# A change to a kernel

A Trainium2 kernel in raw Bass. Each change is traced through the code before it is run; then its result is given, and at the end why.

## The inputs

From the reference program:

~~~python
D_MODEL = 1024
BATCH = 1
SEQ = 512
DEPTH = 1
RET_HEADS = D_MODEL // 256
RET_QK_DIM = D_MODEL
RET_V_DIM = 2 * D_MODEL
RET_HEAD_QK = RET_QK_DIM // RET_HEADS
RET_HEAD_V = RET_V_DIM // RET_HEADS
RET_CHUNK = 128
ROPE_BASE = 10000.0
GN_EPS = 1e-5
CONV_DIM = D_MODEL
CONV_WIDTH = 31
LN_EPS = 1e-5
RMS_EPS = 1e-6
IN_SPLITS = (RET_QK_DIM, RET_QK_DIM, RET_V_DIM, RET_V_DIM, CONV_DIM, CONV_DIM, CONV_DIM, D_MODEL, D_MODEL)
IN_WIDTH = sum(IN_SPLITS)
MEM_LEN = 256
EPS = 1e-6
HEAD_DIM = 64
ATTN_WIDTH = D_MODEL // 2
ATTN_Q_HEADS = ATTN_WIDTH // HEAD_DIM
ATTN_KV_HEADS = 2
ATTN_REP = ATTN_Q_HEADS // ATTN_KV_HEADS
KV_WIDTH = ATTN_KV_HEADS * HEAD_DIM
WINDOW = 128
ATTN_BLOCK = 128
SGU_WIDTH = D_MODEL - ATTN_WIDTH
SGU_GROUP_DIM = 64
SGU_GROUPS = SGU_WIDTH // SGU_GROUP_DIM
SGU_CHUNK = 128
IN_WIDTH_2 = ATTN_WIDTH + 2 * KV_WIDTH + 2 * SGU_WIDTH
X_HEADS = 4
X_HEAD_DIM = D_MODEL // X_HEADS
N_GROUPS = 4
EXPERTS_PER_GROUP = 8
TOP_K = 2
MOE_BLOCK = 256
def setup_inputs(seed=0):
    out = dict(first_inputs(seed))
    for name, value in second_inputs(seed + 1).items():
        if name != "x":
            out[name + "_2"] = value
    return out
def setup_inputs(seed=0):
    import zlib
    import numpy as np
    out = dict(_drawn_inputs(seed))
    spreads = {}
    factors = {'conv_b': 4.25,
     'conv_ln_g': 4.19,
     'conv_ln_b': 8.0,
     'post_norm_g': 3.744,
     'q_norm_2': 2.953,
     'attn_sinks_2': 4.419,
     'sgu_norm_2': 4.14,
     'out_norm_sgu_2': 2.86,
     'norm_cross_2': 6.414,
     'norm_mem_2': 5.247,
     'cq_norm_2': 5.503,
     'ck_norm_2': 5.935,
     'norm_ffn_2': 8.0}
    for name, (base, spread) in spreads.items():
        noise = np.random.default_rng([zlib.crc32(name.encode()), seed]).standard_normal(out[name].shape)
        drawn = base * np.exp(spread * noise) if base else spread * noise
        out[name] = __import__('jax').numpy.asarray(drawn.astype(out[name].dtype))
    for name, factor in factors.items():
        out[name] = (out[name] * factor).astype(out[name].dtype)
    return out
~~~

## The kernel

This version passes the check below. Parts that the changes do not touch are left out, as marked.

~~~python
from contextlib import ExitStack
import concourse.bass as bass
import numpy as np
from concourse import mybir
P = 128
S = 512
D = 1024
MT = S // P
KT = D // P
HEADS, HQK, HV = 4, 256, 512
TAPS = 31
WIN_COLS = (1024, 1024, 2048, 2048, 1024, 1024, 1024, 1024, 1024)
# ... lines 13 to 22 left out
NEG = -1e30
# ... lines 24 to 33 left out
def const_table():
# ... lines 35 to 38 left out
    first = np.where(np.arange(2 * P)[None, :] >= P, band, NEG)
    parts = [
# ... lines 41 to 67 left out
class Stage:
# ... lines 69 to 72 left out
    def place(self, k):
        return self.places[k]
    def before(self, k, i=0):
        b = self.places[k]
        return i * self.per[b] + (self.base[b] + self.places[:k].count(b))
def stages(n, plan):
    base, out = [0] * n, {}
    for name, uses, steps in plan:
        out[name] = st = Stage(base, uses)
        base = [b + steps * p for b, p in zip(base, st.per)]
# ... lines 83 to 85 left out
        self.eng, self.sem, self.base, self.count = eng, sem, 0, 0
# ... lines 87 to 89 left out
    def wait(self, but=0):
        self.eng.wait_ge(self.sem, self.base + (self.count - but))
# ... lines 92 to 97 left out
def from_bank(first, uses):
    return [(first + k) % 8 for k in range(uses)]
GROUP_A, GROUP_B = (1, 2, 5, 6), (0, 3, 4, 7)
CONV_BANKS, TAP_BANKS = (1, 2, 3, 5, 6, 0), (4, 7)
def head_groups(h):
    return (GROUP_A, GROUP_B) if h % 2 else (GROUP_B, GROUP_A)
def head_banks(h):
    first, second = head_groups(h)
    ln = [("ln", (0, 3), 1)] if h == 0 else []
    qk = [(f"hq{h + 1}", first, 1)] if h < HEADS - 1 else []
    return [(f"hv{h}", first, 1), *ln, (f"hz{h}", second, 1), (f"hs{h}", first, 1), (f"ho{h}", second, 1), *qk,
            (f"ht{h}", second, 1)]
MEMORY = (("xv", 0), ("xk", 0), ("xk", 1), ("xv_rest", 0))
def attention_banks(n):
    more = n < MT - 1
    return [*([(f"scores{n + 1}", (0, 1, 2, 3), 1)] if more else []), (f"weights{n}", (4, 5, 2, 3), 1), (f"attn{n + 1}", (4,), 1)]
BANK_PLAN = [
    ("columns", 1, 1), ("hT", KT, 1), ("mod", (1,), 1), ("conv", [CONV_BANKS[(k + 1) % 6] for k in range(5 * KT)], 1), ("hq0", GROUP_A, 1),
    *[stage for h in range(HEADS) for stage in head_banks(h)],
    *[(f"mix{n}", GROUP_A + GROUP_B, 1) for n in range(2)], ("mix2", GROUP_A, 1), ("gate", GROUP_B[2:], 1), ("mix2b", GROUP_B, 1),
    ("out", GROUP_A + GROUP_B, 1),
    ("h2T", KT, 1), ("in2", 16, 1), ("qkT", (0, 1, 2, 3, 0), 1), ("memT", (1, 2, 3, 0), 1), ("attn0", 4, 1), ("sguw", (4, 5), 1),
    ("sgu", (4, 5, 2, 3), 1), *[(f"mem{j}", (6, 7), 1) for j in range(4)], *[stage for n in range(MT) for stage in attention_banks(n)],
# ... lines 121 to 126 left out
CHUNK_PLAN = [
    ("ada", 4, 1), ("conv", [(k + 1) % 3 for k in range(3 * KT)], 1), ("hq0", (1,), 1), *[(f"head{h}", (2, 0, 1), 1) for h in range(HEADS - 1)],
    (f"head{HEADS - 1}", (2, 0), 1),
    ("mix", (1, 2, 0), 1), ("gate", (1, 2), 1), ("mix_rest", (0, 1, 2), 1), ("out", 2, 1), ("in2", (2, 0, 1, 0), 1),
# ... lines 131 to 134 left out
def dense_pieces():
    first, chunk_of, ends = {}, [], {}
    def stage(name, per_chunk, last):
        first[name] = len(chunk_of)
        for j, n in enumerate(per_chunk):
            use = ("mix_rest", j - 3) if name == "mix" and j >= 3 else (name, j)
            chunk_of.extend((*use, k, k == n - 1) for k in range(n))
        ends.update({first[name] + p: fill for p, fill in last.items()})
    stage("conv", (2, 2, 1) * KT, {n: ("conv", n) for n in range(5 * KT)})
    stage("hq0", (4,), {3: ("hq0", 3)})
# ... lines 145 to 155 left out
        stage(name, (4, 4), {3: (name, 3), 7: (name, 7)})
    used = [sum(1 for p in range(g % 4, g + 1, 4) if p not in ends) for g in range(len(chunk_of))]
# ... lines 158 to 163 stand in the diff
BLOCK2_COLS = 5
def build(nc, a, out):
    banks, chunks = stages(8, BANK_PLAN), stages(3, CHUNK_PLAN)
    ctx = ExitStack()
    with ctx:
        def sb(name, shape, dt=F32):
            return ctx.enter_context(nc.sbuf_tensor(name, shape, dt))
        def sem(name):
            return ctx.enter_context(nc.semaphore(name))
        ring = sb("ring", [P, 3, 4096])
# ... lines 174 to 180 left out
        parts = sb("parts", [P, 4, 2, 1024], F32R)
        fifth_part = act_parts[:, 2048:4096].rearrange("p (h n) -> p h n", h=2)
        def piece_parts(n):
            return parts[:, (n - 2) % 5] if (n - 2) % 5 < 4 else fifth_part
        small = sb("small", [P, 512])
        arena = sb("arena", [P, ARENA])
        def cst(name, parts=P):
            lo, hi = CONSTS[name]
            return const[0:parts, lo:hi]
        ident = cst("ident")
# ... lines 191 to 215 left out
        h0 = carve([MT, D])
        x0T = carve([KT, S])
        ada_sum = carve([8, S])
# ... lines 219 to 315 left out
        odd_w = [carve([4096], at=ARENA - MT * D), ring[:, 0, :], carve([4096], at=ARENA - 2 * MT * D)]
# ... lines 317 to 329 left out
        bank_filled = [sem(f"bank{b}_filled") for b in range(8)]
        bank_drained = [sem(f"bank{b}_drained") for b in range(8)]
        weights_landed = [sem(f"weights{s}_landed") for s in range(3)]
        weights_used = [sem(f"weights{s}_used") for s in range(3)]
        const_in, cols_in, x_in, c_in, pos_in, rows_in = (sem(n) for n in (
            "const_in", "cols_in", "x_in", "c_in", "pos_in", "rows_in"))
        ada_ready, mod_ready, h0_ready = sem("ada_sums_ready"), sem("mod_ready"), sem("h0_ready")
# ... lines 337 to 343 left out
        dense_hi = sem("dense_hi_ready")
# ... lines 345 to 347 left out
        qk_ready, v_ready, z_ready = (sem(n) for n in ("qk_ready", "v_ready", "z_ready"))
        decayed_ready, var_ready, std_ready, ret_ready, retT_ready = (sem(n) for n in (
            "decayed_ready", "var_ready", "std_ready", "ret_ready", "retT_ready"))
        gates_stored, gates_in, gates_used, merged_ready = (sem(n) for n in (
            "gates_stored", "gates_in", "gates_used", "merged_ready"))
        ms_ready, rms_ready, x_ready = (sem(n) for n in ("ms_ready", "rms_ready", "x_ready"))
        x_rms_ready, in2_r_ready = sem("x_rms_ready"), sem("in2_r_ready")
        x_back, gains_in, x_tile_ready = sem("x_back"), sem("gains_in"), sem("x_tile_ready")
        row_ready, in2_ready, qk2_ready, qkT_ready = (sem(n) for n in (
            "rows_ready", "in2_ready", "qk2_ready", "qkT_ready"))
        smax_ready, p_ready, pT_ready = (sem(n) for n in ("smax_ready", "p_ready", "pT_ready"))
        sguw_in, sguwT_ready, vc_ready, actT_ready = (sem(n) for n in (
            "sguw_in", "sguwT_ready", "vc_ready", "actT_ready"))
# ... lines 361 to 372 left out
        half_landed = [sem(f"expert_half{n}_landed") for n in range(6)]
        piece_hi = sem("piece_hi_ready")
        piece_split = [sem(f"piece{n}_split") for n in range(12)]
        piece_used = [sem(f"parts{n}_used") for n in range(4)]
        up_used, down_used, up_low_ready = sem("up_pieces_used"), sem("down_pieces_used"), sem("up_low_rows_ready")
        xg_rows_ready, w1_half_used = sem("xg_rows_ready"), sem("w1_half_used")
# ... lines 379 to 385 stand in the diff
        bn6, mv, st_std = mini(96, 24), mini(120, 8), mini(128, 4)
        gn_r = mini(132, 4)
        mx, nmx, den = mini(136, 32), mini(168, 32), mini(200, 32)
# ... lines 389 to 398 left out
        c_col = mini(480, 8)
        e_one = mini(488, 4)
        mod_shift, mod_scale = mini(492, 8), mini(500, 8)
# ... lines 402 to 411 left out
        w_ada = a["w_ada"][0].rearrange("(p t) n -> p t n", t=KT)
        def piece_released(eng, g):
            if g in PIECE_FILLS:
                stage, k = PIECE_FILLS[g]
                eng.wait_ge(bank_filled[banks[stage].place(k)], banks[stage].before(k) + 1)
# ... lines 417 to 420 left out
        def _(sp):
            def chunk(stage, j, halves, i=0):
                st = chunks[stage]
                s, n = st.place(j), st.before(j, i)
                if not (isinstance(n, int) and n == 0):
                    sp.wait_ge(weights_used[s], n)
                for dst, src in halves(ring[:, s, :]):
                    sp.dma_start(dst, src).then_inc(weights_landed[s], 16)
            def pair(r, src):
                k, n = src.shape[1], src.shape[2]
                v = r[:, 0:k * n].rearrange("p (k n) -> p k n", k=k)
                return [(v[:, 0:k // 2, :], src[:, 0:k // 2, :]), (v[:, k // 2:k, :], src[:, k // 2:k, :])]
# ... lines 433 to 436 left out
            sp.dma_start(c_col, a["c"][0].rearrange("(p t) -> p t", t=KT)).then_inc(c_in, 16)
            sp.dma_start(const[:, :], a["const"]).then_inc(const_in, 16)
# ... lines 439 to 452 stand in the diff
                chunk("conv", 3 * t, lambda r: both(r, columns(OFF_UV), columns(OFF_UG)))
                chunk("conv", 3 * t + 1, lambda r: both(r, columns(OFF_GA), columns(OFF_GB)))
                chunk("conv", 3 * t + 2, lambda r: pair(r, columns(OFF_ZC)))
# ... lines 456 to 461 left out
            head_qk("hq0", 0, 0)
            for h in range(HEADS):
                chunk(f"head{h}", 0, lambda r: pair(r, w_in[:, :, OFF_V + h * HV:OFF_V + (h + 1) * HV]))
                chunk(f"head{h}", 1, lambda r: pair(r, w_in[:, :, OFF_Z + h * HV:OFF_Z + (h + 1) * HV]))
# ... lines 466 to 471 left out
            def mix_chunk(j):
                src = (w_ret[:, 0:KT], w_ret[:, KT:], w_conv)[j // 2]
                stage, use = ("mix", j) if j < 3 else ("mix_rest", j - 3)
                chunk(stage, use, lambda r: pair(r, src[:, :, j % 2 * 512:(j % 2 + 1) * 512]))
# ... lines 476 to 484 left out
            ada("gate", 0, 4)
            ada("gate", 1, 5)
            for j in (3, 4, 5):
                mix_chunk(j)
            sp.wait_ge(actT_ready, 3 * KT)
# ... lines 490 to 505 left out
            sp.wait_ge(actT_ready, 6 * KT)
            for dst, v in ((qn_row, "q_norm_2"), (kn_row, "k_norm_2"), (sgun_row, "sgu_norm_2"), (sink_row, "attn_sinks_2")):
                sp.dma_start(dst, row(a[v]).partition_broadcast(P)).then_inc(gains_in, 16)
            sp.wait_ge(weights_used[2], chunks["moe"].before(2))
# ... lines 510 to 514 left out
            sp.wait_ge(actT_ready, 7 * KT)
            for dst, v in ((cqn_row, "cq_norm_2"), (ckn_row, "ck_norm_2")):
                sp.dma_start(dst, row(a[v]).partition_broadcast(P)).then_inc(mem_in, 16)
# ... lines 518 to 520 left out
            def expert_weights(j, expert, odd, landed=None, used=None):
                place, src = expert_place(j, odd), experts_w[j][bass.ds(expert, 1)].rearrange("o p n -> p (o n)")
                for n in range(2):
                    dst, half = place[:, n * 2048:(n + 1) * 2048], src[:, n * 2048:(n + 1) * 2048]
                    if used is not None:
                        sp.wait_ge(half_landed[2 * j + n], landed)
# ... lines 527 to 532 left out
                    sp.dma_start(dst, half).then_inc(half_landed[2 * j + n], 16)
            def ring_free(k):
                sp.wait_ge(weights_used[k], chunks["moe"].before(k))
# ... lines 536 to 538 left out
            sp.wait_ge(actT_ready, 9 * KT)
# ... lines 540 to 556 left out
            for m in range(MT):
                sp.wait_ge(bank_filled[banks["route"].place(m)], banks["route"].before(m) + 1)
# ... lines 559 to 582 left out
        def _(pe):
            def landed(stage, j, i=0):
                st = chunks[stage]
                pe.wait_ge(weights_landed[st.place(j)], (st.before(j, i) + 1) * 32)
                return ring[:, st.place(j), :]
            def bank(stage, k, i=0):
                st = banks[stage]
                n = st.before(k, i)
                if not (isinstance(n, int) and n == 0):
                    pe.wait_ge(bank_drained[st.place(k)], n)
                return ps[:, st.place(k), :]
            def filled(stage, k, last):
                last.then_inc(bank_filled[banks[stage].place(k)], 1)
            def product(o, lhs, rhs):
                for k, (l, r) in enumerate(zip(lhs, rhs)):
                    mm = pe.matmul(o, l, r, start=(k == 0), stop=(k == len(lhs) - 1))
                return mm
            def turn(stage, k, pieces, n=P, i=0):
                o = bank(stage, k, i)
                pe.nop().then_inc(settled, 1)
                for q, piece in enumerate(pieces):
                    rows = piece.shape[0]
                    f = int(np.prod(piece.shape[1:]))
                    mm = pe.transpose(o[0:f, q * n:q * n + rows], piece, ident[0:rows, 0:rows])
                filled(stage, k, mm)
            def project(stage, srcT, mtiles, widths, rows_wait=None):
                k = 0
                for j, n in enumerate(widths):
                    r = landed(stage, j)
                    w = r[:, 0:KT * n].rearrange("p (k n) -> p k n", k=KT)
                    for m in range(mtiles):
# ... lines 614 to 616 left out
                        mm.then_inc(bank_filled[banks[stage].place(k)], 1)
# ... lines 618 to 624 left out
            def split(g):
                pe.wait_ge(dense_split, g + 1)
                return parts[:, g % 4]
            def piece_done(g, last):
                if g not in PIECE_FILLS:
                    last.then_inc(piece_used[g % 4], 1)
            def split_project(stage, widths, g, first_bank=0, ready=None, beside=None):
                k = first_bank
                for n in widths:
                    ks = 1024 // n
                    for q in range(KT // ks):
                        w = split(g).rearrange("p h (k n) -> p h k n", k=ks)
                        for m in range(MT):
                            o = bank(stage, k + m) if q == 0 else ps[:, banks[stage].place(k + m), :]
                            for c in range(ks):
                                t = q * ks + c
                                if ready is not None and k == first_bank and m == 0:
                                    pe.wait_ge(actT_ready, ready + t + 1)
                                mm = split_product(o[:, 0:n], hi_lo(actT[:, :, t, m * P:(m + 1) * P]),
                                                   hi_lo(w[:, :, c, :]), t == 0, t == KT - 1)
                            if q == KT // ks - 1:
                                filled(stage, k + m, mm)
# ... lines 647 to 653 left out
            nrow = ROWS
            o = bank("columns", 0)
# ... lines 656 to 684 stand in the diff
                    mm = conv_step(o, w, t)
                filled("conv", n, mm)
            def four_tiles(outs, k0, g, ready=None):
                for q in range(4):
                    w = split(g + q).rearrange("p h (k n) -> p h k n", k=2)
                    for k in range(4):
                        o = ps[:, banks[outs].place(k0 + k), :] if q else bank(outs, k0 + k)
                        for c in range(2):
                            if ready is not None and k == 0:
                                pe.wait_ge(actT_ready, ready + 2 * q + c + 1)
                            mm = split_product(o, hi_lo(w[:, :, c, k * P:(k + 1) * P]), hi_lo(actT[:, :, 2 * q + c, :]),
                                               q == 0 and c == 0, q == 3 and c == 1)
                        if q == 3:
                            filled(outs, k0 + k, mm)
                    piece_done(g + q, mm)
            def head_out(h):
                pe.wait_ge(qk_ready, (h + 1) * 4)
                for j in range(MT):
                    o = bank(f"hs{h}", j)[:, 0:S - j * P]
                    filled(f"hs{h}", j, product(o, [qk_rot[:, 2 + c, j * P:(j + 1) * P] for c in range(2)],
                                                [qk_rot[:, c, j * P:S] for c in range(2)]))
                pe.wait_ge(v_ready, (h + 1) * MT)
                for m in range(MT):
                    pe.wait_ge(decayed_ready, h * MT + m + 1)
                    filled(f"ho{h}", m, product(bank(f"ho{h}", m),
                                                [decayed[:, j, m * P:(m + 1) * P] for j in range(m + 1)],
                                                [v_tok[:, j, :] for j in range(m + 1)]))
            def feature_mean(k):
                pe.wait_ge(ln_sum_ready, k + 1)
                filled("ln", k, product(bank("ln", k), [cst("mean")], [conv_sum]))
            def turn_head(h):
                pe.wait_ge(ret_ready, (h + 1) * MT)
                for e in range(4):
                    turn(f"ht{h}", e, [z_tok[:, m, e * P:(e + 1) * P] for m in range(MT)])
            four_tiles("hq0", 0, PIECE["hq0"])
# ... lines 720 to 916 left out
            def up(stage, b, odd, i=0):
                st = banks[stage]
# ... lines 919 to 925 left out
                pe.wait_ge(bank_drained[st.place(0)], st.before(0, i))
                for n in range(2, 8):
# ... lines 928 to 931 left out
                    for c in range(2):
# ... lines 933 to 937 left out
                        else:
                            rows = xgT[:, t].rearrange("p h s -> p (h s)")
# ... lines 940 to 947 left out
            def down(c):
                st = banks["moe"]
                ys = [bank("moe", 4 + g, c) for g in range(2)]
                pe.wait_ge(bank_drained[st.place(3)], st.before(3, c))
                for n in range(4):
                    pe.wait_ge(piece_split[8 + n], c + 1)
                    w = piece_parts(8 + n)
                    for g in range(2):
                        rows = hidT[:, n].rearrange("p h s -> p (h s)")
# ... lines 957 to 966 left out
            pe.wait_ge(block_w_ready, 1)
# ... lines 968 to 979 left out
            pe.wait_ge(bank_drained[banks["moe"].place(3)], banks["moe"].before(3, steps))
            for g in range(2):
                for n in range(4):
                    if g == 0:
                        pe.wait_ge(piece_split[8 + n], steps + 1)
                    w, rows = piece_parts(8 + n), hidT[:, n].rearrange("p h s -> p (h s)")
# ... lines 986 to 989 left out
        def _(act):
            own = Chain(act, act_own)
            def full(stage, k, i=0):
                st = banks[stage]
                act.wait_ge(bank_filled[st.place(k)], st.before(k, i) + 1)
                return ps[:, st.place(k), :]
            def drained(stage, k, ins):
                ins.then_inc(bank_drained[banks[stage].place(k)], 1)
            def release(stage, j):
                act.nop().then_inc(weights_used[chunks[stage].place(j)], 1)
            split_to = [0]
            def ahead(upto):
                for g in range(split_to[0], upto):
                    stage, j, k, _ = PIECE_CHUNK[g]
                    st = chunks[stage]
                    if k == 0:
                        act.wait_ge(weights_landed[st.place(j)], (st.before(j) + 1) * 32)
                    if g >= 4:
                        piece_released(act, g - 4)
                    act.copy(parts[:, g % 4, 0, :], ring[:, st.place(j), k * 1024:(k + 1) * 1024]).then_inc(dense_hi, 1)
                split_to[0] = max(upto, split_to[0])
            sets = [0]
            def roots(src, dst, eps_col, scale=1.0):
                sets[0] += 1
                act.wait_ge(ms_ready, sets[0])
                act.activation(dst, src, ACT.Sqrt, bias=eps[:, eps_col:eps_col + 1], scale=scale).then_inc(rms_ready, 1)
# ... lines 1016 to 1032 left out
            for m in range(MT):
                own(act.activation(h0[:, m, :], x0[:, m, :], ACT.Square, accum_out=st_ms[:, m:m + 1]))
# ... lines 1035 to 1037 left out
            act.wait_ge(ms_ready, sets[0])
            for m in range(MT):
                act.activation(h0[:, m, :], x0[:, m, :], ACT.Copy, scale=st_r[:, m:m + 1]).then_inc(h0_ready, 1)
# ... lines 1041 to 1054 left out
            for t in range(KT):
                own(act.copy(x0T[:, t, :], full("hT", t)))
                own.wait()
                drained("hT", t, act.nop())
# ... lines 1059 to 1064 stand in the diff
            act.wait_ge(angles_ready, 1)
            own(act.activation(sinT, angle, ACT.Sin))
            own(act.activation(cosT, turns, ACT.Sin))
# ... lines 1068 to 1070 left out
            for i in range(KT):
                n = p = 5 * i
                ahead(n + 5)
                if i:
                    act.wait_ge(apad_ready, i)
                o = full("conv", p + 1)
# ... lines 1077 to 1079 left out
                drained("conv", p + 1, act.nop())
                ahead(n + 6)
                act.wait_ge(gates_stored, (i + 1) * 16)
                for g in range(2):
                    own(act.activation(sig_g[:, g, :], full("conv", p + 2 + g), ACT.Sigmoid))
                    own.wait()
                    drained("conv", p + 2 + g, act.nop())
                    ahead(n + 7 + g)
# ... lines 1088 to 1093 left out
                act.activation(sig_z, full("conv", p + 4), ACT.Sigmoid).then_inc(sig_z_ready, 1)
                ahead(n + 9)
# ... lines 1096 to 1152 left out
            for n in range(3):
# ... lines 1154 to 1156 left out
                for q in range(4):
                    ahead(g + 8 * n + 9 + q)
                    src = (retT[:, KT:, :], conv_backT, mergedT)[n]
# ... lines 1160 to 1191 left out
            for k, m in enumerate(OUT_TILES):
                out_squares(MT + k, st_ms[:, m:m + 1])
                act.activation(st_rms[:, m:m + 1], st_ms[:, m:m + 1], ACT.Sqrt, bias=st_ms[:, 12 + m:13 + m],
                               scale=1.0 / D).then_inc(rms_ready, 1)
# ... lines 1196 to 1212 left out
            for k in range(16):
# ... lines 1214 to 1218 left out
                dst, n = ((q_tok, 512), (kv_tok, 256), (u_tok, 512), (g_tok, 512))[j]
# ... lines 1220 to 1228 left out
            def memory(j):
                stage, half = MEMORY[j]
                half = 1 if stage == "xv_rest" else half
                for m in range(MM):
                    dst = (xk_tok if stage == "xk" else xv_tok)[:, m, half * 512:(half + 1) * 512]
# ... lines 1234 to 1316 left out
            def row_root(m):
# ... lines 1318 to 1320 left out
                act.activation(st_rms[:, m:m + 1], st_ms[:, m:m + 1], ACT.Sqrt, bias=eps[:, 0:1], scale=1.0 / D).then_inc(rms_ready, 1)
# ... lines 1322 to 1330 left out
            def high(n, block, odd, used=None, ends=None):
# ... lines 1332 to 1336 left out
                src = expert_place(n // 4, odd)
                act.copy(piece_parts(n)[:, 0, :], src[:, n % 4 * 1024:(n % 4 + 1) * 1024]).then_inc(piece_hi, 1)
# ... lines 1339 to 1356 left out
            def gate(stage, i=0):
# ... lines 1358 to 1399 left out
        def _(dve):
            own = Chain(dve, dve_own)
            def full(stage, k, i=0):
                st = banks[stage]
                dve.wait_ge(bank_filled[st.place(k)], st.before(k, i) + 1)
                return ps[:, st.place(k), :]
            def drained(stage, k, ins):
                ins.then_inc(bank_drained[banks[stage].place(k)], 1)
            def mean_squares(srcs, dst, junk, ready_n=None):
# ... lines 1409 to 1412 left out
                dve.nop().then_inc(ms_ready, 1)
# ... lines 1414 to 1419 left out
            def reciprocals(lo, hi):
                sets[0] += 1
                dve.wait_ge(rms_ready, sets[0])
                own(dve.reciprocal(st_r[:, lo:hi], st_rms[:, lo:hi]))
                own.wait()
            def low_T(stage, n, col):
                for t in range(KT):
# ... lines 1427 to 1436 left out
                    dve.nop().then_inc(actT_ready, 1)
            for n, v in enumerate((RMS_EPS, GN_EPS, LN_EPS)):
                own(dve.memset(eps[:, n:n + 1], v))
            own.wait()
            dve.nop().then_inc(ms_ready, 1)
# ... lines 1442 to 1445 left out
            own(dve.tensor_scalar(angle, angle, cst("freq"), None, ALU.mult))
# ... lines 1447 to 1450 left out
            own(dve.tensor_scalar(turns, turns, magic, None, ALU.subtract))
# ... lines 1452 to 1465 left out
            dve.nop().then_inc(angles_ready, 1)
            dve.wait_ge(c_in, 16)
# ... lines 1468 to 1476 stand in the diff
                        own.wait(1)
# ... lines 1478 to 1484 stand in the diff
                dve.nop().then_inc(ada_ready, 1)
            for g in range(4):
                weigh_rows("ada", g, ada_sum[:, 2 * g:2 * g + 2, :])
                if g == 0:
                    reciprocals(0, MT)
                    dve.nop().then_inc(ms_ready, 1)
                    o = full("columns", 0)
                    own(dve.tensor_copy(cols[:, :, :], o[:, 0:KT * ROWS].rearrange("p (t r) -> p t r", t=KT)))
# ... lines 1493 to 1506 stand in the diff
            own.wait()
            own(dve.scalar_tensor_tensor(out=mod_scale, in0=mod_scale, scalar=1.0, in1=cols[:, :, ROWS - 3],
                                         op0=ALU.add, op1=ALU.mult))
# ... lines 1510 to 1515 stand in the diff
                                      ALU.mult, ALU.add))
                own.wait()
                own(dve.tensor_tensor(actT[:, 1, t, :], x0T[:, t, :], actT[:, 0, t, :].bitcast(F32), ALU.subtract))
                own.wait()
                dve.nop().then_inc(actT_ready, 1)
# ... lines 1521 to 1523 left out
            for i in range(KT):
                p = 5 * i
                o = full("conv", p)
# ... lines 1527 to 1531 left out
                drained("conv", p, dve.nop())
# ... lines 1533 to 1548 left out
                own(dve.tensor_tensor(zconvT[:, i, :], full("conv", p + 4), sig_z, ALU.mult))
                own.wait()
                drained("conv", p + 4, dve.nop())
# ... lines 1552 to 1601 left out
            def low_rows(n, srcs):
                for t, v in srcs:
# ... lines 1604 to 1606 left out
                    dve.nop().then_inc(actT_ready, 1)
# ... lines 1608 to 1676 left out
            for n in range(3):
# ... lines 1678 to 1685 left out
                if n == 0:
                    for g in range(2):
                        weigh_rows("gate", g, gate_sum[:, 2 * g:2 * g + 2, :])
                if n == 1:
                    for g in range(2):
                        own(dve.tensor_tensor(gate_post[:, g * 512:(g + 1) * 512], full("gate", g),
                                              post_g[:, g * 512:(g + 1) * 512], ALU.mult))
                        own.wait()
                        drained("gate", g, dve.nop())
            dve.wait_ge(x_back, 32)
            for k, m in enumerate(OUT_TILES):
                reciprocals(m, m + 1)
                for half, use in enumerate((m, MT + k)):
                    lo = half * 512
                    own(dve.scalar_tensor_tensor(out=y_tok[:, m, lo:lo + 512], in0=full("out", use), scalar=st_r[:, m:m + 1],
                                                 in1=gate_post[:, lo:lo + 512], op0=ALU.mult, op1=ALU.mult))
                own.wait()
                for use in (m, MT + k):
                    drained("out", use, dve.nop())
                dve.tensor_tensor(x[:, m, :], x[:, m, :] if m else x0_early, y_tok[:, m, :], ALU.add).then_inc(row_ready, 1)
            dve.nop().then_inc(x_ready, 1)
            low_T("h2T", 6, TAPS + 3)
            dve.wait_ge(x_rms_ready, MT)
            own(dve.reciprocal(in2_r, st_rms[:, MT:2 * MT]))
            own.wait()
            dve.nop().then_inc(in2_r_ready, 1)
# ... lines 1712 to 1716 left out
            dve.nop().then_inc(ms_ready, 1)
# ... lines 1718 to 1740 left out
            dve.nop().then_inc(ms_ready, 1)
# ... lines 1742 to 1770 left out
            def columns(v, n):
                lo = 16 * (n % 2)
                return v[:, lo:lo + AH], v[:, lo + AH:lo + 2 * AH]
            def window_max(n):
                mask = cst("band" if n else "first").unsqueeze(1).to_broadcast([P, 2, 2 * P])
                st = s_tok[n % 2]
# ... lines 1777 to 1805 left out
            for n in range(MT):
                if n < MT - 1:
                    window_max(n + 1)
                total, inv = columns(den, n)[0], columns(mx, n)[1]
                dve.wait_ge(sink_exp, n + 1)
                dve.wait_ge(p_ready, AH * (n + 1))
                own(dve.tensor_tensor(total, total, columns(nmx, n)[1], ALU.add))
# ... lines 1813 to 1829 left out
            dve.nop().then_inc(ms_ready, 1)
# ... lines 1831 to 1834 left out
            def add_out(stage, tile_done=None):
                for k in range(8):
                    v = x[:, k % MT, (k // MT) * 512:(k // MT + 1) * 512]
                    o = full(stage, k)
                    own(dve.tensor_tensor(v, o, v, ALU.add))
                    own.wait()
                    drained(stage, k, dve.nop())
                    if tile_done is not None and k >= MT:
                        dve.nop().then_inc(tile_done, 1)
                dve.nop().then_inc(x_ready, 1)
            dve.wait_ge(mem_in, 48)
            own(dve.scalar_tensor_tensor(out=ckn_row, in0=cqn_row, scalar=XD ** -0.5, in1=ckn_row, op0=ALU.mult, op1=ALU.mult))
            dve.wait_ge(xkv_ready, 6)
            for m in range(MM):
                head_squares(xk_tok[:, m, :], XH, XD, st_ms[:, XH * m:XH * (m + 1)], x_sq)
            dve.nop().then_inc(ms_ready, 1)
# ... lines 1851 to 1876 left out
            dve.nop().then_inc(ms_ready, 1)
# ... lines 1878 to 1976 left out
            own(dve.tensor_tensor_scan(incl, cst("ones")[:, 0:EXPERTS], nblk, float(EXPERTS), ALU.mult, ALU.add))
# ... lines 1978 to 2027 left out
            def low(n, done, odd):
                src = expert_place(n // 4, odd)
                dve.wait_ge(piece_hi, done + 1)
                dve.tensor_tensor(piece_parts(n)[:, 1, :], src[:, n % 4 * 1024:(n % 4 + 1) * 1024],
                                  piece_parts(n)[:, 0, :].bitcast(F32), ALU.subtract).then_inc(piece_split[n], 1)
# ... lines 2033 to 2046 left out
            dve.nop().then_inc(block_w_ready, 1)
# ... lines 2048 to 2050 left out
            def rest(stage, k, dst, i=0):
                o = full(stage, k, i).rearrange("p (t n) -> p t n", t=KT)
                drained(stage, k, dve.tensor_tensor(dst[:, :, 1, :], o, dst[:, :, 0, :].bitcast(F32), ALU.subtract))
            def low_hidden(stage, c, i=0):
                dve.wait_ge(hidT_hi, c + 1)
                o = full(stage, 3, i)[:, 0:4 * SLOTS].rearrange("p (t n) -> p t n", t=4)
                drained(stage, 3, dve.tensor_tensor(hidT[:, :, 1, :], o, hidT[:, :, 0, :].bitcast(F32), ALU.subtract))
# ... lines 2058 to 2070 left out
            def hidden(stage, b, i=0):
# ... lines 2072 to 2075 left out
                st = banks[stage]
                dve.wait_ge(bank_drained[st.place(1)], st.before(1, i) + 1)
# ... lines 2078 to 2085 left out
            rest("moe0", 0, xgT)
# ... lines 2087 to 2116 left out
                low(n, steps * 10 + (n - 2), 1)
            add_rows(steps, by_half=True)
# ... lines 2119 to 2125 stand in the diff
                    st = chunks[stage]
                    pool.wait_ge(dense_hi, g + 1)
                    pool.tensor_tensor(parts[:, g % 4, 1, :], ring[:, st.place(j), k * 1024:(k + 1) * 1024],
                                       parts[:, g % 4, 0, :].bitcast(F32), ALU.subtract).then_inc(dense_split, 1)
                    if last:
                        pool.wait_ge(dense_split, g + 1)
                        pool.nop().then_inc(weights_used[st.place(j)], 1)
                split_to[0] = upto
            def taps(i, lo, hi):
# ... lines 2135 to 2139 left out
                if hi == POOL_TAPS:
                    own.wait()
# ... lines 2142 to 2148 stand in the diff
                taps(i, 2, 5)
                lows(5 * i + 8)
# ... lines 2151 to 2153 left out
            for lo, hi in ((0, 2), (2, 4), (4, KT)):
                pool.wait_ge(memT_hi, hi)
                pool.tensor_tensor(actT[:, 1, lo:hi, 0:MEM], memT[:, lo:hi, :], actT[:, 0, lo:hi, 0:MEM].bitcast(F32),
                                   ALU.subtract).then_inc(memT_ready, hi - lo)
                if hi == 4:
                    lows(PIECE["xv"] + 3)
            lows(len(PIECE_CHUNK))
# ... lines 2161 to 2171 left out
            def add_to_out(c):
                pool.wait_ge(y_sum_ready, c + 1)
                pool.tensor_copy(idx_out[:, :], slot_tok[:, bass.ds(c, 1)]).then_inc(idx_out_ready, 1)
                pool.wait_ge(idx_out_ready, c + 1)
# ... lines 2176 to 2181 left out
            def turned(stage, i=0):
                st = banks[stage]
                pool.wait_ge(bank_filled[st.place(0)], st.before(0, i))
# ... lines 2185 to 2217 left out
~~~

## The check

Each version is built for the chip and then run in the instruction-level simulator with its race detector on. The run must end, and the outputs must be finite and agree with the reference within bounds. A version can fail by a data race, a semaphore race, a deadlock, NaN or inf, wrong values, a read of memory that it has not written, or a refusal by the build. The simulator fills memory that was never written with NaN and refuses most reads of bytes that still belong to an earlier tile.

## Change 1, to the kernel above

~~~diff
--- before.py
+++ after.py
@@ -158,6 +158,7 @@
     return first, chunk_of, ends, used
 PIECE, PIECE_CHUNK, PIECE_FILLS, PIECE_USES = dense_pieces()
 POOL_TAPS = 9
+ADA_ROWS = 6
 ROWS = TAPS + 3 + 5 + 3
 FFN_COL = TAPS + 7
 LOGITS = 8 + EXPERTS
@@ -379,7 +380,7 @@
         dense_split = sem("dense_pieces_split")
         pool_own, actT_hi, h3T_ready = sem("pool_own"), sem("actT_hi_ready"), sem("h3T_ready")
         conv_stored, conv_back = sem("conv_stored"), sem("conv_back")
-        block_w_ready, slot_w_ready, idx_out_ready = sem("block_w_ready"), sem("slot_w_ready"), sem("idx_out_ready")
+        block_w_ready, ada_half_landed, idx_out_ready = sem("block_w_ready"), sem("ada_half_landed"), sem("idx_out_ready")
         settled = sem("settled")
         out_done = sem("out_done")
         st_ms, st_rms, st_r = mini(0, 32), mini(32, 32), mini(64, 32)
@@ -439,14 +440,22 @@
             sp.dma_start(x0, x_v).then_inc(x_in, 16)
             def ada(stage, j, g):
                 chunk(stage, j, lambda r: pair(r, w_ada[:, :, g * 512:(g + 1) * 512]))
+            def ada_halves(j):
+                st = chunks["ada"]
+                s, n = st.place(j), st.before(j)
+                if n:
+                    sp.wait_ge(weights_used[s], n)
+                (dst, src), rest = pair(ring[:, s, :], w_ada[:, :, j * 512:(j + 1) * 512])
+                sp.dma_start(dst, src).then_inc(ada_half_landed, 16)
+                sp.dma_start(*rest).then_inc(weights_landed[s], 16)
             sp.wait_ge(const_in, 16)
-            ada("ada", 0, 0)
+            ada_halves(0)
             sp.wait_ge(x_in, 16)
-            ada("ada", 1, 1)
+            ada_halves(1)
             sp.wait_ge(weights_landed[0], 32)
-            ada("ada", 2, 2)
+            ada_halves(2)
             sp.wait_ge(weights_landed[1], 32)
-            ada("ada", 3, 3)
+            ada_halves(3)
             for t in range(KT):
                 def columns(off):
                     return w_in[:, :, off + t * P:off + (t + 1) * P]
@@ -656,29 +665,43 @@
             for t in range(KT):
                 pe.transpose(o[:, t * nrow:(t + 1) * nrow], colrows[:, t * P:(t + 1) * P], ident[0:nrow, 0:nrow])
             filled("columns", 0, pe.transpose(o[:, KT * nrow:KT * nrow + 8], sgub_rows[:, :], ident[0:8, 0:8]))
-            pe.wait_ge(h0_ready, MT)
-            for t in range(KT):
-                turn("hT", t, [h0[:, m, t * P:(t + 1) * P] for m in range(MT)])
-            o = bank("mod", 0)
-            for g in range(4):
+            mod = bank("mod", 0)
+            def mod_columns(g):
+                place = chunks["ada"].place(g)
+                w = landed("ada", g).rearrange("p (k n) -> p k n", k=KT)
+                for c in range(4):
+                    for t in range(ADA_ROWS, KT):
+                        mm = pe.matmul(mod[:, 4 * g + c:4 * g + c + 1], w[:, t, c * P:(c + 1) * P], c_col[:, t:t + 1],
+                                       start=t == ADA_ROWS, stop=False)
+                mm.then_inc(weights_used[place], 1)
                 pe.wait_ge(ada_ready, g + 1)
                 n = 2 if g < 3 else 1
                 for c in range(4):
-                    mm = product(o[:, 4 * g + c:4 * g + c + 1], [ada_sum[:, 2 * g + q, c * P:(c + 1) * P] for q in range(n)],
-                                 [cst("ones")[:, 0:1]] * n)
-            filled("mod", 0, mm)
+                    for q in range(n):
+                        mm = pe.matmul(mod[:, 4 * g + c:4 * g + c + 1], ada_sum[:, 2 * g + q, c * P:(c + 1) * P], cst("ones")[:, 0:1],
+                                       start=False, stop=q == n - 1)
+                return mm
+            mod_columns(0)
+            mod_columns(1)
+            pe.wait_ge(h0_ready, MT)
+            for t in range(KT):
+                if t == KT // 2:
+                    mod_columns(2)
+                turn("hT", t, [h0[:, m, t * P:(t + 1) * P] for m in range(MT)])
+            filled("mod", 0, mod_columns(3))
             def conv_weights(n):
                 return split(n).rearrange("p h (k n) -> p h k n", k=KT)
             def conv_step(o, w, t):
                 return split_product(o, hi_lo(w[:, :, t, :]), hi_lo(actT[:, :, t, :]), t == 0, t == KT - 1)
-            first = [(bank("conv", n), conv_weights(n)) for n in range(2)]
-            for t in range(KT):
-                pe.wait_ge(actT_ready, t + 1)
-                for n, (o, w) in enumerate(first):
-                    mm = conv_step(o, w, t)
-                    if t == KT - 1:
-                        filled("conv", n, mm)
-            for n in range(2, 5 * KT):
+            first = [bank("conv", n) for n in range(3)]
+            for ts, units in (((0, 1), (0, 1)), ((0, 1), (2,)), (range(2, KT), (0, 1, 2))):
+                for t in ts:
+                    pe.wait_ge(actT_ready, t + 1)
+                    for n in units:
+                        mm = conv_step(first[n], conv_weights(n), t)
+                        if t == KT - 1:
+                            filled("conv", n, mm)
+            for n in range(3, 5 * KT):
                 w = conv_weights(n)
                 o = bank("conv", n)
                 for t in range(KT):
@@ -1059,6 +1082,8 @@
             ahead(2)
             act.wait_ge(mod_ready, 1)
             for t in range(KT):
+                if t == 2:
+                    ahead(3)
                 act.activation(actT[:, 0, t, :], x0T[:, t, :], ACT.Identity, bias=mod_shift[:, t:t + 1],
                                scale=mod_scale[:, t:t + 1]).then_inc(actT_hi, 1)
             ahead(4)
@@ -1468,9 +1493,14 @@
             def weigh_rows(stage, j, dst):
                 st = chunks[stage]
                 s = st.place(j)
-                dve.wait_ge(weights_landed[s], (st.before(j) + 1) * 32)
+                rows = ADA_ROWS if stage == "ada" else KT
+                if stage == "ada":
+                    dve.wait_ge(ada_half_landed, (j + 1) * 16)
+                    dve.nop().then_inc(weights_landed[s], 16)
                 w = ring[:, s, :].rearrange("p (k n) -> p k n", k=KT)
-                for t in range(KT):
+                for t in range(rows):
+                    if t == (KT // 2 if stage == "ada" else 0):
+                        dve.wait_ge(weights_landed[s], (st.before(j) + 1) * 32)
                     if t < 2:
                         own(dve.tensor_scalar(dst[:, t, :], w[:, t, :], c_col[:, t:t + 1], None, ALU.mult))
                     else:
@@ -1478,7 +1508,8 @@
                         own(dve.scalar_tensor_tensor(out=dst[:, t % 2, :], in0=w[:, t, :], scalar=c_col[:, t:t + 1],
                                                      in1=dst[:, t % 2, :], op0=ALU.mult, op1=ALU.add))
                 own.wait()
-                dve.nop().then_inc(weights_used[s], 1)
+                if stage == "gate":
+                    dve.nop().then_inc(weights_used[s], 1)
                 if stage == "ada" and j == 3:
                     own(dve.tensor_tensor(dst[:, 0, :], dst[:, 0, :], dst[:, 1, :], ALU.add))
                     own.wait()
@@ -1493,14 +1524,6 @@
                     own(dve.tensor_copy(sgub[:, :], o[:, KT * ROWS:KT * ROWS + 8]))
                     own.wait()
                     drained("columns", 0, dve.nop())
-            for g in range(2):
-                stage, j, k, last = PIECE_CHUNK[g]
-                s = chunks[stage].place(j)
-                dve.wait_ge(dense_hi, g + 1)
-                dve.tensor_tensor(parts[:, g, 1, :], ring[:, s, k * 1024:(k + 1) * 1024],
-                                  parts[:, g, 0, :].bitcast(F32), ALU.subtract).then_inc(dense_split, 1)
-            dve.wait_ge(dense_split, 2)
-            dve.nop().then_inc(weights_used[s], 1)
             o = full("mod", 0)
             own(dve.tensor_tensor(mod_shift, o[:, 0:KT], cols[:, :, ROWS - 2], ALU.add))
             own(dve.tensor_tensor(mod_scale, o[:, KT:2 * KT], cols[:, :, ROWS - 1], ALU.add))
@@ -1510,6 +1533,9 @@
             own.wait()
             drained("mod", 0, dve.nop())
             dve.nop().then_inc(mod_ready, 1)
+            dve.wait_ge(dense_hi, 1)
+            dve.tensor_tensor(parts[:, 0, 1, :], ring[:, chunks["conv"].place(0), 0:1024], parts[:, 0, 0, :].bitcast(F32),
+                              ALU.subtract).then_inc(dense_split, 1)
             for t in range(KT):
                 dve.wait_ge(actT_hi, t + 1)
                 own(dve.tensor_scalar(x0T[:, t, :], x0T[:, t, :], mod_scale[:, t:t + 1], mod_shift[:, t:t + 1],
@@ -2119,7 +2145,7 @@
         @block.gpsimd
         def _(pool):
             own = Chain(pool, pool_own)
-            split_to = [2]
+            split_to = [1]
             def lows(upto):
                 for g in range(split_to[0], upto):
                     stage, j, k, last = PIECE_CHUNK[g]
@@ -2142,7 +2168,7 @@
                     own(pool.tensor_tensor(products[:, 0, :], products[:, 0, :], products[:, 1, :], ALU.add))
                     own.wait()
                     pool.nop().then_inc(pool_taps_ready, 1)
-            pool.wait_ge(dense_split, 2)
+            pool.wait_ge(dense_split, 1)
             lows(4)
             for i in range(KT):
                 lows(5 * i + 7)
~~~

### Trace

1. Hunks in order.
- H1: `ADA_ROWS = 6`.
- H2: semaphore name `slot_w_ready` becomes `ada_half_landed`.
- H3 (SP): `ada_halves(j)` sends the first half of ring slot s to `ada_half_landed` and the second to `weights_landed[s]`.
- H4 (PE): `mod = bank("mod", 0)` moves above the hT turns. `mod_columns(g)` reads ring rows 6 and 7 and `ada_sum`, increments `weights_used`, and uses new start flags. The first conv loop takes three units.
- H5 (ACT): `ahead(3)` inside the actT loop at t == 2.
- H6 (DVE): `weigh_rows` covers rows 0..5 for ada, adds 16 to `weights_landed[s]`, and drops the `weights_used` increment for ada.
- H7: the DVE loop for pieces 0 and 1 is removed.
- H8: DVE splits piece 0 after `mod_ready`.
- H9, H10 (Pool): `split_to = [1]`, wait `dense_split` 1.

2. H1, names and space. No buffer grows, and the semaphore count is unchanged. No printed line uses `slot_w_ready`; uses in left-out lines cannot be seen. c_col columns 6 and 7 are [128, 1] moving operands, and ring rows are SBUF stationary operands of 128 columns. Both suit the tensor engine.

3. H3, slot counts. The plan has `("ada", 4, 1)` over three slots. Slots 0, 1, 2, 0 fit the waits on `weights_landed[0]` and `[1]`. `before(3)` is 1, so use 3 waits `weights_used[0]` >= 1. For use 0, landed[0] reaches 32 from 16 by the second-half DMA and 16 by the DVE nop. Use 3 brings it to 64, and both parts are required. The totals agree with `landed` on PE.

4. H3, is the shared half semaphore safe? SP issues half 0 after `const_in`, then half 1 after `x_in`. Neither wait covers the landing of half 0. DVE waits `ada_half_landed` >= 16 for j = 0. The Trainium skill's DMA page says that two DMAs in flight on one semaphore can fill a count together, since completion is not FIFO per queue. Some engines of half 1 may therefore supply part of the 16 while half 0 is incomplete. This is a possible semaphore race, dependent on timing or on how the detector treats one queue.

5. H4, bank allocation. What does the moved `bank("mod", 0)` wait for? The helper is `n = st.before(k, i)`, then `pe.wait_ge(bank_drained[st.place(k)], n)` when n is not 0. The plan, which the diff does not change, begins `("columns", 1, 1), ("hT", KT, 1), ("mod", (1,), 1)`. `stages` adds each stage's uses to `base` before the next stage. The int form of uses is resolved in left-out `Stage` lines. `from_bank` and the ada slots indicate consecutive places, so the eight hT uses over eight banks take each bank once, bank 1 among them. With columns in bank 0, base[1] at "mod" is 1. Had columns started elsewhere, the eight hT uses would still contribute one for bank 1.

6. Who raises `bank_drained[1]` to that value? The hT use in bank 1 is drained by ACT: `own(act.copy(x0T[:, t, :], full("hT", t)))`, then `drained("hT", t, act.nop())`. `full` needs `bank_filled[1]`, which PE raises in `turn("hT", t, ...)`. Before the change the turns stood ahead of `o = bank("mod", 0)`, so the count could arrive. Now PE meets the wait first, and the turns come after `mod_columns(0)` and `mod_columns(1)` in the same instruction stream.

7. By hand: PE fills "columns" and issues the wait `bank_drained[1]` >= 1 with the value at 0. The columns drain from DVE goes to its own bank and cannot supply the hT release. ACT prepares h0 and then stands at `full("hT", 0)`. DVE runs `weigh_rows` for 0, 1 and 2. Its j = 3 call needs ada use 3, for which SP waits `weights_used[0]` >= 1. That increment is now on PE's `mm.then_inc(weights_used[place], 1)`, behind the stuck wait. PE, ACT, SP and DVE all stop. The cycle is closed on every schedule.

8. H4, the ring release, supposing PE went on. For slot 1, PE increments `weights_used[1]` after rows 6 and 7, before `pe.wait_ge(ada_ready, g + 1)`. SP then issues conv use 0 into slot 1, columns 0..2047, on `weights_used[1]` >= 1. DVE may still be reading rows 0..3 of that slot, since its increment was removed. Slot 0 for ada 3 is safer: SP waits `weights_landed[1]` >= 32, which includes the DVE nop issued after `own.wait()` of j = 0. The slot 1 overwrite is a data race, but it lies beyond the hang.

9. H4, accumulation bits. For g = 0 the c loop starts columns 0, 1, 2, 3 with `start=t == ADA_ROWS`. The Trainium skill's PSUM page says that a first matmul clears the written bits of the whole 2 KiB bank in the quadrants it writes. After c = 3 only column 3 keeps its bit. The later `start=False` product from `ada_sum` overwrites columns 0..2, losing rows 6 and 7. On a chip the mod values would be wrong, again only after the hang. With mod held open across the turns, bank 1 would also receive an hT tile.

10. H4, conv order: units 0 and 1 run t = 0, 1; unit 2 then catches up; all three take t = 2..7. They sit in banks 2, 3 and 5, so their open groups share no bank. `conv_weights(n)` waits `dense_split` n + 1 each time, and unit 2 needs 3.

11. H5 to H10: ACT has issued actT tiles 0 and 1 before `ahead(3)`, so PE's first unit work is not held by it. Conv use 1 needs `weights_used[2]`, which `mod_columns(2)` gives. DVE raises `dense_split` to 1, Pool waits for 1 and then handles piece 1 behind `dense_hi` 2, releasing conv slot 1 through `if last`. The removed DVE release is thus replaced, and the increments by DVE and Pool are ordered.

12. Weighing. The wait from steps 5 to 7 can never be met and stops PE before any mod matmul. The early release and the lost partial sums stand behind it. The shared half-load semaphore is met earlier in time but depends on completion overlap and its detection. The forecast is a deadlock at the mod bank wait, with a semaphore race as the main alternative.

Verdict before the run: it deadlocks (chance of passing: 3 in 100).

### Result

The version failed with a semaphore race.

~~~text
SemaphoreRace: DVE (I-8737) waits for semaphore $252 ada_half_landed >= 16, which can be met by SP (I-56) (incremented it to 16) and also by SP (I-59) (incremented it to 32): on hardware the wait may pass after either.
~~~

## Trying a fix

Step 4 found it: SP's I-56 and I-59 share `ada_half_landed`, so DVE's wait for 16 can count both; halves 2 and 3 repeat the slip. Steps 5 to 9 name the hidden bank wait, early release and lost partial sums. Each half needs its predecessor landed; `mod` needs its own bank.

~~~diff
--- before.py
+++ after.py
@@ -113,5 +113,6 @@
     return [*([(f"scores{n + 1}", (0, 1, 2, 3), 1)] if more else []), (f"weights{n}", (4, 5, 2, 3), 1), (f"attn{n + 1}", (4,), 1)]
 BANK_PLAN = [
-    ("columns", 1, 1), ("hT", KT, 1), ("mod", (1,), 1), ("conv", [CONV_BANKS[(k + 1) % 6] for k in range(5 * KT)], 1), ("hq0", GROUP_A, 1),
+    ("columns", 1, 1), ("mod", (1,), 1), ("hT", (2, 3, 4, 5, 6, 7, 0, 2), 1),
+    ("conv", [CONV_BANKS[(k + 1) % 6] for k in range(5 * KT)], 1), ("hq0", GROUP_A, 1),
     *[stage for h in range(HEADS) for stage in head_banks(h)],
     *[(f"mix{n}", GROUP_A + GROUP_B, 1) for n in range(2)], ("mix2", GROUP_A, 1), ("gate", GROUP_B[2:], 1), ("mix2b", GROUP_B, 1),
@@ -446,4 +447,6 @@
                 if n:
                     sp.wait_ge(weights_used[s], n)
+                if j:
+                    sp.wait_ge(ada_half_landed, j * 16)
                 (dst, src), rest = pair(ring[:, s, :], w_ada[:, :, j * 512:(j + 1) * 512])
                 sp.dma_start(dst, src).then_inc(ada_half_landed, 16)
@@ -670,12 +673,12 @@
                 place = chunks["ada"].place(g)
                 w = landed("ada", g).rearrange("p (k n) -> p k n", k=KT)
+                pe.wait_ge(ada_ready, g + 1)
+                n = 2 if g < 3 else 1
                 for c in range(4):
                     for t in range(ADA_ROWS, KT):
                         mm = pe.matmul(mod[:, 4 * g + c:4 * g + c + 1], w[:, t, c * P:(c + 1) * P], c_col[:, t:t + 1],
                                        start=t == ADA_ROWS, stop=False)
-                mm.then_inc(weights_used[place], 1)
-                pe.wait_ge(ada_ready, g + 1)
-                n = 2 if g < 3 else 1
-                for c in range(4):
+                    if c == 3:
+                        mm.then_inc(weights_used[place], 1)
                     for q in range(n):
                         mm = pe.matmul(mod[:, 4 * g + c:4 * g + c + 1], ada_sum[:, 2 * g + q, c * P:(c + 1) * P], cst("ones")[:, 0:1],
~~~

Each SP wait orders the next half's increment after every increment that DVE counts, without another semaphore. Bank 1 now holds `mod` alone until DVE drains it; `stages` recomputes later counts. PE releases the ring after `ada_ready` and finishes each column before the next start. The main risk is a left-out assumption about the places of `hT` or a second hidden race, but the printed counts close. Chance of passing: 77 in 100.

The patched version passed the check.

The pass confirms the patched program in the simulator; it was not run on a chip. The race is cured, but SP's added waits also end the overlap between first halves. "Each half needs its predecessor landed" is too strict: with the shared semaphore it would also do to issue each half after DVE's wait for the half before it had passed, and separate semaphores would do without either order. PE's ring products now all wait for `ada_ready`. Moving only their release behind that wait would cure the slot overwrite, but not the lost sums: with a start flag on every column, the ring products of a later column must follow the `ada_sum` products of the column before it. Only the first column's ring products could still run before the wait. The bank and PE hunks were not tested alone; the default places of `hT` rest on left-out lines.

## Why change 1 failed

An increment that a wait did not count is safe when it is ordered after the wait, or after the increments that were counted. That rule is settled from the tools' source. Before the change, both halves of an `ada` chunk went to the slot's own `weights_landed[s]`, and slot reuse stood behind `weights_used[s]`. By the Trainium skill's DMA page, a chip could read rows of half 0 before they land.

The trace in hindsight. Step 12 went wrong. Step 4 had the pair and the mechanism, but called it "possible" and "dependent on timing". Step 12 then ranked it under the mod-bank hang, although it called the load semaphore "met earlier in time". The checker reports that a wait can be met by either increment. No printed wait of the failing version orders SP's second half-load after DVE's first wait or after the first load's landing, so the ambiguity is there on every schedule.

The other findings were not run alone. The early release and the lost sums hold on the printed code; the hang also rests on the likely default places of `hT`. The patched version has none of them:
- the hang of steps 5 to 7: `("mod", (1,), 1)` now precedes `hT`, which leaves bank 1;
- the early slot release of step 8: the `weights_used` increment now follows the `ada_ready` wait;
- the lost partial sums of step 9: each column gets its ring products and its `ada_sum` products before the next column starts.

To carry over. When a change puts several loads on one DMA semaphore, take each wait on it and the loads that its count leaves out. The increments of those loads must be ordered after that wait, or after the increments that it counts. Loads that the wait counts together, as the two halves of a chunk are in a wait for 32, need no order between them. If a load that the count leaves out is ordered in neither way, count a semaphore race as certain, and rank it before a hang that lies later in the run.
